# Reordering of the squared-sum, gate-matmul and y-split schedules across ACT, DVE and PE in a two-layer decoder trunk

A Trainium2 kernel in raw Bass, reviewed for correctness before it was run.

## The reference

~~~python
import math
import jax, jax.numpy as jnp
from jax import lax
import numpy as np
D_MODEL = 1024
BATCH = 1
SEQ = 512
DEPTH = 2
DEC_BATCH = 8
DEC_SEQ = 1
PAST_LEN = 4096
PAGE_SIZE = 128
MIX_W = D_MODEL
W_A = MIX_W // 2
W_B = MIX_W - W_A
H_A = 8
HD_A = W_A // H_A
H_B = 8
HD_B = W_B // H_B
CHUNK = 128
CONV_W = 4
C_RG = 8.0
D_FF = 2816
PLE_DIM = 256
IN_W = 2 * W_A + 2 * W_B
EPS = 1e-6
kernel_name = "hymba_gmlp_rglru_macaron_decoder_step"
def rms_norm(x, g):
    xf = x.astype(jnp.float32)
    y = xf * lax.rsqrt(jnp.mean(xf * xf, axis=-1, keepdims=True) + EPS)
    return (y * g.astype(jnp.float32)).astype(x.dtype)
def layer_norm(x, g, b):
    xf = x.astype(jnp.float32)
    mu = jnp.mean(xf, axis=-1, keepdims=True)
    xc = xf - mu
    y = xc * lax.rsqrt(jnp.mean(xc * xc, axis=-1, keepdims=True) + EPS)
    return (y * g.astype(jnp.float32) + b.astype(jnp.float32)).astype(x.dtype)
def swiglu(x, wg, wu, wd):
    return (jax.nn.silu(x @ wg) * (x @ wu)) @ wd
def chunk_spatial_gate(v, w_s, b_s):
    B, L, _ = v.shape
    n = -(-L // CHUNK)
    vp = jnp.pad(v, ((0, 0), (0, n * CHUNK - L), (0, 0)))
    vc = vp.reshape(B, n, CHUNK, H_A, HD_A)
    mask = jnp.tril(jnp.ones((CHUNK, CHUNK), dtype=bool))
    w = jnp.where(mask[None], w_s, jnp.zeros_like(w_s))
    s = jnp.einsum('hij,bnjhd->bnihd', w, vc) + b_s.T[None, None, :, :, None]
    return s.reshape(B, n * CHUNK, W_A)[:, :L]
def causal_conv(x, buf, w, b):
    L = x.shape[1]
    xp = jnp.concatenate([buf.astype(x.dtype), x], axis=1)
    y = b
    for k in range(CONV_W):
        y = y + xp[:, k:k + L] * w[k]
    return y, xp[:, -(CONV_W - 1):]
def block_diag(x, w, b):
    B, L, _ = x.shape
    xh = x.reshape(B, L, H_B, HD_B)
    return jnp.einsum('blhi,hij->blhj', xh, w).reshape(B, L, W_B) + b
def rg_lru(x, h0, w_r, b_r, w_i, b_i, lam):
    xf = x.astype(jnp.float32)
    r = jax.nn.sigmoid(block_diag(xf, w_r.astype(jnp.float32), b_r.astype(jnp.float32)))
    i = jax.nn.sigmoid(block_diag(xf, w_i.astype(jnp.float32), b_i.astype(jnp.float32)))
    log_a = -C_RG * r * jax.nn.softplus(-lam.astype(jnp.float32))
    a = jnp.exp(log_a)
    u = jnp.sqrt(jnp.maximum(-jnp.expm1(2.0 * log_a), 0.0)) * (i * xf)
    def step(h, inp):
        a_t, u_t = inp
        h = a_t * h + u_t
        return h, h
    hT, hs = lax.scan(step, h0.astype(jnp.float32), (jnp.swapaxes(a, 0, 1), jnp.swapaxes(u, 0, 1)))
    return jnp.swapaxes(hs, 0, 1).astype(x.dtype), hT.astype(h0.dtype)
def hybrid_mix(h, buf, h0, w_in, ln_v_g, ln_v_b, w_s, b_s, conv_w, conv_b,
               w_r, b_r, w_i, b_i, lam, w_out):
    z = h @ w_in
    u = jax.nn.gelu(z[..., :W_A])
    v = layer_norm(jax.nn.gelu(z[..., W_A:2 * W_A]), ln_v_g, ln_v_b)
    xr = z[..., 2 * W_A:2 * W_A + W_B]
    gt = z[..., 2 * W_A + W_B:]
    y_a = u * chunk_spatial_gate(v, w_s, b_s)
    xc, new_buf = causal_conv(xr, buf, conv_w, conv_b)
    yr, hT = rg_lru(xc, h0, w_r, b_r, w_i, b_i, lam)
    y_b = yr * jax.nn.gelu(gt)
    out = jnp.concatenate([y_a, y_b], axis=-1) @ w_out
    return out, v, new_buf, hT
def setup_inputs(seed: int = 0) -> dict:
    key = jax.random.key(seed)
    ks = iter(jax.random.split(key, 48))
    f32 = jnp.float32
    def nrm(shape, scale):
        return jax.random.normal(next(ks), shape, f32) * scale
    def gain(shape):
        return 1.0 + 0.05 * jax.random.normal(next(ks), shape, f32)
    x_prompt = nrm((BATCH, SEQ, D_MODEL), 1.0)
    x_sample = nrm((DEC_BATCH, DEC_SEQ, D_MODEL), 1.0)
    state_h = nrm((DEPTH, DEC_BATCH, W_B), 0.5)
    state_conv = nrm((DEPTH, DEC_BATCH, CONV_W - 1, W_B), 1.0)
    p_prompt = nrm((DEPTH, BATCH, SEQ, PLE_DIM), 1.0)
    p_sample = nrm((DEPTH, DEC_BATCH, DEC_SEQ, PLE_DIM), 1.0)
    u_a = jax.random.uniform(next(ks), (DEPTH, W_B), f32, minval=0.9, maxval=0.999)
    a0 = u_a ** (1.0 / C_RG)
    lam = jnp.log(a0) - jnp.log1p(-a0)
    return {
        "x_prompt": x_prompt, "x_sample": x_sample,
        "state_h": state_h, "state_conv": state_conv,
        "p_prompt": p_prompt, "p_sample": p_sample,
        "n_ffn1": gain((DEPTH, D_MODEL)),
        "w_ffn1_gate": nrm((DEPTH, D_MODEL, D_FF), D_MODEL ** -0.5),
        "w_ffn1_up": nrm((DEPTH, D_MODEL, D_FF), D_MODEL ** -0.5),
        "w_ffn1_down": nrm((DEPTH, D_FF, D_MODEL), D_FF ** -0.5),
        "n_mix": gain((DEPTH, D_MODEL)),
        "w_in": nrm((DEPTH, D_MODEL, IN_W), D_MODEL ** -0.5),
        "ln_v_g": gain((DEPTH, W_A)),
        "ln_v_b": nrm((DEPTH, W_A), 0.02),
        "w_s": nrm((DEPTH, H_A, CHUNK, CHUNK), CHUNK ** -0.5),
        "b_s": gain((DEPTH, H_A, CHUNK)),
        "conv_w": nrm((DEPTH, CONV_W, W_B), CONV_W ** -0.5),
        "conv_b": nrm((DEPTH, W_B), 0.02),
        "w_r": nrm((DEPTH, H_B, HD_B, HD_B), HD_B ** -0.5),
        "b_r": nrm((DEPTH, W_B), 0.02),
        "w_i": nrm((DEPTH, H_B, HD_B, HD_B), HD_B ** -0.5),
        "b_i": nrm((DEPTH, W_B), 0.02),
        "lam": lam,
        "w_out": nrm((DEPTH, MIX_W, D_MODEL), MIX_W ** -0.5),
        "n_ffn2": gain((DEPTH, D_MODEL)),
        "w_ffn2_gate": nrm((DEPTH, D_MODEL, D_FF), D_MODEL ** -0.5),
        "w_ffn2_up": nrm((DEPTH, D_MODEL, D_FF), D_MODEL ** -0.5),
        "w_ffn2_down": nrm((DEPTH, D_FF, D_MODEL), D_FF ** -0.5),
        "n_ple": gain((DEPTH, D_MODEL)),
        "w_ple_gate": nrm((DEPTH, D_MODEL, D_MODEL), D_MODEL ** -0.5),
        "w_ple_proj": nrm((DEPTH, PLE_DIM, D_MODEL), PLE_DIM ** -0.5),
        "n_final": gain((D_MODEL,)),
    }
def reference(x_prompt, x_sample, state_h, state_conv, p_prompt, p_sample,
              n_ffn1, w_ffn1_gate, w_ffn1_up, w_ffn1_down,
              n_mix, w_in, ln_v_g, ln_v_b, w_s, b_s, conv_w, conv_b,
              w_r, b_r, w_i, b_i, lam, w_out,
              n_ffn2, w_ffn2_gate, w_ffn2_up, w_ffn2_down,
              n_ple, w_ple_gate, w_ple_proj, n_final):
    B = x_prompt.shape[0]
    xp, xs = x_prompt, x_sample
    buf_p0 = jnp.zeros((B, CONV_W - 1, W_B), x_prompt.dtype)
    h_p0 = jnp.zeros((B, W_B), state_h.dtype)
    hp_out, cp_out, hs_out, cs_out, vs_out = [], [], [], [], []
    for i in range(DEPTH):
        def layer(x, p, buf, h0):
            x = x + 0.5 * swiglu(rms_norm(x, n_ffn1[i]), w_ffn1_gate[i], w_ffn1_up[i], w_ffn1_down[i])
            mix, v, new_buf, hT = hybrid_mix(
                rms_norm(x, n_mix[i]), buf, h0, w_in[i], ln_v_g[i], ln_v_b[i], w_s[i], b_s[i],
                conv_w[i], conv_b[i], w_r[i], b_r[i], w_i[i], b_i[i], lam[i], w_out[i])
            x = x + mix
            x = x + 0.5 * swiglu(rms_norm(x, n_ffn2[i]), w_ffn2_gate[i], w_ffn2_up[i], w_ffn2_down[i])
            gate = jax.nn.sigmoid(rms_norm(x, n_ple[i]) @ w_ple_gate[i])
            x = x + gate * (p @ w_ple_proj[i])
            return x, v, new_buf, hT
        xp, _, cbuf_p, hT_p = layer(xp, p_prompt[i], buf_p0, h_p0)
        xs, v_s, cbuf_s, hT_s = layer(xs, p_sample[i], state_conv[i], state_h[i])
        hp_out.append(hT_p)
        cp_out.append(cbuf_p)
        hs_out.append(hT_s)
        cs_out.append(cbuf_s)
        vs_out.append(v_s)
    y_prompt = rms_norm(xp, n_final)
    y_sample = rms_norm(xs, n_final)
    state_h_prompt = jnp.stack(hp_out)
    state_conv_prompt = jnp.stack(cp_out)
    state_h_sample = jnp.stack(hs_out)
    state_conv_sample = jnp.stack(cs_out)
    chunk_v_sample = jnp.stack(vs_out)
    return (y_prompt, y_sample, state_h_prompt, state_conv_prompt, state_h_sample, state_conv_sample, chunk_v_sample)
_drawn_inputs = setup_inputs
def setup_inputs(seed=0):
    import zlib
    import numpy as np
    out = dict(_drawn_inputs(seed))
    spreads = {}
    factors = {'ln_v_b': 2.88, 'b_r': 8.0, 'b_i': 7.075, 'n_ffn2': 2.68, 'n_ple': 19.723}
    for name, (base, spread) in spreads.items():
        noise = np.random.default_rng([zlib.crc32(name.encode()), seed]).standard_normal(out[name].shape)
        drawn = base * np.exp(spread * noise) if base else spread * noise
        out[name] = __import__('jax').numpy.asarray(drawn.astype(out[name].dtype))
    for name, factor in factors.items():
        out[name] = (out[name] * factor).astype(out[name].dtype)
    return out
~~~

## The kernel before

This version passed the check below.

Parts that the change does not touch are left out, as marked.

~~~python
from contextlib import ExitStack
import concourse.bass as bass
from concourse import mybir
F32 = mybir.dt.float32
F32R = mybir.dt.float32r
ALU = mybir.AluOpType
ACT = mybir.ActivationFunctionType
P = 128
DEPTH, SEQ, NSAMP, DM, DFF, PLE = 2, 512, 8, 1024, 2816, 256
WA = WB = 512
CONV = 4
CHUNK = 128
HD = 64
TOK = SEQ + NSAMP
HALF = TOK // 2
XT = DM // P
MT = WA // P
NCH = SEQ // CHUNK
EPS = 1e-6
LRU_C = 8.0
FFN_CHUNKS = (8, 8, 6)
assert sum(FFN_CHUNKS) * P == DFF
SLOTS = 4
UNIT = 8 * P
AHEAD = 3
V_AFTER = 3
FFN_UNITS = sum(2 * t + XT for t in FFN_CHUNKS)
U_F1 = 0
U_XR = U_F1 + FFN_UNITS
U_GT = U_XR + MT
U_V = U_GT + V_AFTER
U_U = U_GT + 2 * MT
U_OUT = U_U + MT
U_F2 = U_OUT + XT
U_PP = U_F2 + FFN_UNITS
U_PG = U_PP + XT // 2
UNITS = U_PG + XT
TOTAL = DEPTH * UNITS
G_F1 = 0
G_XR = G_F1 + FFN_UNITS
G_GT = G_XR + MT
G_U = G_GT + MT
G_OUT = G_U + MT
G_F2 = G_OUT + XT
G_PP = G_F2 + FFN_UNITS
G_PG = G_PP + XT // 2
GROUPS = G_PG + XT
HT0 = sum(FFN_CHUNKS)
HT = 2 * HT0 + XT
Y_ORDER = (MT, MT + 1, 0, MT + 2, 1, MT + 3, 2, 3)
FS_MIX = 2 * MT
FS = 2 * HT0 + FS_MIX + XT
def gate_unit(m):
    return U_GT + m if m < V_AFTER else U_V + MT + m - V_AFTER
V_G = 0
V_GF = V_G + DEPTH * 4 * XT
V_LAM = V_GF + XT
V_BR = V_LAM + DEPTH * MT
V_BI = V_BR + DEPTH * MT
V_CW = V_BI + DEPTH * MT
V_CB = V_CW + DEPTH * MT * CONV
V_W00 = V_CB + DEPTH * MT
V_B00 = V_W00 + DEPTH * MT
V_LG = V_B00 + DEPTH * MT
V_LB = V_LG + DEPTH * MT
NV = V_LB + DEPTH * MT
S_H, S_C, S_HS, S_CS = 0, 1, 4, 4 + NSAMP
NS = S_CS + 3 * NSAMP
# ... lines 69 to 71 left out
def trunk(nc, weights, x_in, p_in, vecs_in, ln_in, bs_in, ws_in, bd_in, sc_in, sh_in,
          y_out, st_out, v_out):
    ctx = ExitStack()
    with ctx:
        def sb(name, shape, dt=F32):
            return ctx.enter_context(nc.sbuf_tensor(name, shape, dt))
        def sem(name):
            return ctx.enter_context(nc.semaphore(name))
# ... lines 80 to 108 left out
        XRW = TOK + CONV - 1
# ... lines 110 to 119 left out
        SUMS = XT - 1
        VN = 2 * (NCH + 1) + 1 + (NCH + 1)
        def vn_tile(t):
            return 2 * (NCH + 1) + 1 + t + 1
        Y_DVE = XT - 2
        CS_STEPS = 2 * CONV - 1
        LAM_STEPS = 25
# ... lines 127 to 134 left out
        main = [ctx.enter_context(nc.psum_tensor(f"main{i}", [P, 2, 512], F32)) for i in range(2)]
        aux = [ctx.enter_context(nc.psum_tensor(f"aux{i}", [P, 2, 512], F32)) for i in range(2)]
# ... lines 137 to 206 left out
        def gain(stat, o):
            return vecs[:, V_G + stat * XT + o:V_G + stat * XT + o + 1]
        def vec(base, layer, m):
            c = base + layer * MT + m
            return vecs[:, c:c + 1]
        def used(n):
            if isinstance(n, int) and U_PP <= n % UNITS < U_PG:
                return 2 * PLE
            return UNIT
        def sums(eng, stat):
            for o in range(1, XT - 1 if stat == 4 * DEPTH else XT):
                n = stat * XT + o
                eng.wait_ge(sq_s, n + 1)
                if o == 1:
                    if stat:
                        eng.wait_ge(st1, stat)
                    eng.tensor_tensor(rs_sum, sq(n - 1), sq(n), ALU.add).then_inc(ssum_s, 1)
                else:
                    eng.wait_ge(ssum_s, stat * SUMS + o - 1)
                    eng.tensor_tensor(rs_sum, rs_sum, sq(n), ALU.add).then_inc(ssum_s, 1)
        block = ctx.enter_context(nc.Block())
        @block.sync
        def _(sp):
            sp.dma_start(vecs[:, :], vecs_in).then_inc(vec_s, 16)
            sp.dma_start(raw[:, 0, :], weights[0, :, :]).then_inc(raw_in[0], 16)
            for o in range(XT):
                sp.dma_start(x[:, o, :], x_in[:, o, :]).then_inc(x_in_s[o], 16)
            for n in range(1, SLOTS):
                sp.dma_start(raw[:, n, :], weights[n, :, :]).then_inc(raw_in[n], 16)
# ... lines 236 to 252 left out
        def _(pool):
# ... lines 254 to 262 left out
            def load_layer(l):
                if l > 0:
                    pool.wait_ge(hlo, HT * l - HT + HT0 + XT)
                    pool.wait_ge(sg_ev, 2 * MT * l)
                    pool.wait_ge(stc, MT * 2 * l)
# ... lines 268 to 272 left out
                pool.dma_start(sh0[:, :, :].rearrange("p m b -> p (m b)"), sh_in[l]).then_inc(par_s, 16)
                for q in range(2):
                    for j in range(2):
                        pool.dma_start(bd[HD * j:HD * j + HD, q, :, HD * j:HD * j + HD],
                                       bd_in[l, j, q]).then_inc(par_s, 16)
                pool.wait_ge(par_s, 9 * 16 * (l + 1))
                pool.affine_select(out=ws[:, :, :], in_=ws[:, :, :], compare_op=ALU.is_ge, fill=0.0,
                                   base=0, pattern=[[0, 2 * MT], [1, CHUNK]],
                                   channel_multiplier=-1).then_inc(mask_s, 1)
            def conv_states(l):
                for m in range(MT):
                    c = l * MT + m
                    pool.wait_ge(evac, l * GROUPS + G_XR + m + 1)
                    xs = xr[:, m % 2, SEQ + CONV - 1:XRW]
                    def cw(k):
                        return vecs[:, V_CW + c * CONV + k:V_CW + c * CONV + k + 1]
                    pool.tensor_scalar(xc[:, m, SEQ:TOK], sconv[:, m, 0, :], cw(0), vec(V_CB, l, m),
                                       ALU.mult, ALU.add).then_inc(cs_s, 1)
                    for k in range(1, CONV):
                        pool.wait_ge(cs_s, c * CS_STEPS + 2 * k - 1)
                        pool.tensor_scalar(tap, sconv[:, m, k, :] if k < CONV - 1 else xs, cw(k), None,
                                           ALU.mult).then_inc(cs_s, 1)
                        pool.wait_ge(cs_s, c * CS_STEPS + 2 * k)
                        pool.tensor_tensor(xc[:, m, SEQ:TOK], xc[:, m, SEQ:TOK], tap, ALU.add).then_inc(cs_s, 1)
                    pool.tensor_copy(states[:, l, m, S_C:S_C + 3], xr[:, m % 2, SEQ:SEQ + 3]).then_inc(pst, 1)
                    pool.tensor_copy(states[:, l, m, S_CS:S_CS + 2 * NSAMP],
                                     sconv[:, m, 1:3, :].rearrange("p k b -> p (k b)")).then_inc(pst, 1)
                    pool.tensor_copy(states[:, l, m, S_CS + 2 * NSAMP:NS],
                                     xr[:, m % 2, SEQ + 3:SEQ + 3 + NSAMP]).then_inc(pst, 1)
            load_layer(0)
            for l in range(DEPTH):
                sums(pool, 4 * l + 1)
                conv_states(l)
                S = slice(P - 32, P)
                pool.wait_ge(vn, VN * l + vn_tile(NCH))
                pool.tensor_tensor(ln[S, 0, :], vt[S, NCH, :], ln[S, 0, :], ALU.mult).then_inc(vp, 1)
                pool.wait_ge(vp, 2 * l + 1)
                pool.tensor_tensor(ln[S, 0, :], ln[S, 0, :], ln[S, 1, :], ALU.add).then_inc(vp, 1)
                pool.wait_ge(vp, 2 * l + 2)
                pool.dma_start(v_out[l, :, :], ln[P - NSAMP:P, 0, :]).then_inc(v_st, 16)
                pool.wait_ge(v_st, 16 * (l + 1))
                pool.wait_ge(sg, MT * (l + 1))
                pool.dma_start(praw, p_in[l]).then_inc(p_s, 16)
                sums(pool, 4 * l + 2)
                if l + 1 < DEPTH:
                    load_layer(l + 1)
                sums(pool, 4 * l + 3)
                sums(pool, 4 * l + 4)
            pool.wait_ge(rb_s, 4 * DEPTH + 1)
            for o in range(Y_DVE, XT):
                pool.wait_ge(yg, o + 1)
                pool.tensor_tensor(x[:, o, :], proj[:, o, :], rstd_b[:, :], ALU.mult).then_inc(y_p, 1)
        @block.tensor
        def _(pe):
            def acc(ps, s, kts, hi, lo, order=None, k_wait=None, stop=None, mids=None, col0=0):
                order = order or range(kts)
                order = list(order)
                for a, k in enumerate(order):
                    if k_wait is not None:
                        k_wait(a)
                    w = slice(col0 + k * P, col0 + (k + 1) * P)
# ... lines 334 to 342 left out
            def free_main(G, first_after_v=0, layer=0):
                if first_after_v == 1:
                    pe.wait_ge(evac, G)
                elif first_after_v == 2:
                    pe.wait_ge(v_ev, (NCH + 1) * (layer + 1))
                else:
                    if not (isinstance(G, int) and G < 2):
                        pe.wait_ge(evac, G - 1)
            def stat1(stat):
                if stat == 0:
                    pe.wait_ge(const_s, 7)
                final = stat == 4 * DEPTH
                pe.wait_ge(ssum_s, SUMS * (stat + 1) - (1 if final else 0))
                for q in range(2):
                    last = pe.matmul(aux[1][:, q, 0:HALF], ones[:, :], rs_sum[:, q * HALF:(q + 1) * HALF],
                                     start=True, stop=not final)
                if final:
                    pe.wait_ge(sq_s, XT * (stat + 1))
                    for q in range(2):
                        last = pe.matmul(aux[1][:, q, 0:HALF], ones[:, :], sq(XT - 1)[:, q * HALF:(q + 1) * HALF],
                                         start=False, stop=True)
                last.then_inc(st1, 1)
            def ffn(l, which, u0, g0):
                stat = 4 * l + 2 * which
                n, G, h = l * UNITS + u0, l * GROUPS + g0, l * HT + which * (HT0 + XT)
                for c, tiles in enumerate(FFN_CHUNKS):
                    def up(n, G, par, first=False):
                        for j in range(2 * 2):
                            weights_in(n + j)
                            free_main(G + j)
                            kw, mids = None, None
                            if first and j == 0:
                                kw = lambda a: pe.wait_ge(xlo, XT * stat + a + 1)
                            if first and j == (stat == 0):
                                mids = {6: lambda: stat1(stat)}
                            acc(main[(par + j) % 2], j, XT, *xparts(l), k_wait=kw,
                                mids=mids).then_inc(unit, 1)
                    par = main_slot(G)
                    start = 0
                    if c == 0:
                        up(n, G, par, True)
                        start = 1
                    with pe.Fori(start, tiles // 2) as i:
                        up(i * 4 + n, i * 4 + G, par)
                    n, G, h = n + 2 * tiles, G + 2 * tiles, h + tiles
                    with pe.Fori(0, 2) as i:
                        for j in range(4):
# ... lines 390 to 392 left out
                            if j == 0:
                                kw = lambda a: pe.wait_ge(hlo, h - tiles + a + 1)
                            acc(main[(par + j) % 2], j, tiles, *hparts(l), k_wait=kw).then_inc(unit, 1)
                    n, G = n + XT, G + XT
            def lru_gates(l, m):
                pe.wait_ge(conv_s, (CONV - 1) * (l * MT + m + 1))
                pe.wait_ge(cs_s, CS_STEPS * (l * MT + m + 1))
# ... lines 400 to 410 left out
            for l in range(DEPTH):
                N, G0 = l * UNITS, l * GROUPS
                x_hi, x_lo = xparts(l)
                ffn(l, 0, U_F1, G_F1)
                stat = 4 * l + 1
                for m in range(MT):
                    n, G = N + U_XR + m, G0 + G_XR + m
                    weights_in(n)
                    free_main(G)
                    kw, mids = None, None
                    if m == 0:
                        kw = lambda a: pe.wait_ge(xlo, XT * stat + a + 1)
                        mids = {6: lambda: stat1(stat)}
                    if m == 3:
                        mids = {6: lambda: lru_gates(l, 0)}
                    acc(main[main_slot(G)], m, XT, x_hi, x_lo, k_wait=kw, mids=mids).then_inc(unit, 1)
                    if m == 1:
                        pe.wait_ge(rb_s, stat + 1)
                        for t in range(NCH + 1):
                            c = t * P if t < NCH else TOK - P
                            last = pe.matmul(aux[0][:, 0, t:t + 1], rstd_b[:, c:c + P], ident[:, 0:1],
                                             start=True, stop=True)
# ... lines 433 to 435 left out
                            for j in range(2):
                                last = pe.matmul(aux[0][HD * j:HD * (j + 1), 1, t * CHUNK:(t + 1) * CHUNK],
                                                 ones[:, 0:HD], ws[:, 2 * t + j, :], start=True, stop=True)
                        last.then_inc(rsum, 1)
                def output_gate(m):
                    n, G = N + gate_unit(m), G0 + G_GT + m
                    weights_in(n)
                    free_main(G, first_after_v=m - V_AFTER + 1 if m >= V_AFTER else 0, layer=l)
                    acc(main[main_slot(G)], n % SLOTS, XT, x_hi, x_lo,
                        mids={4: lambda: lru_gates(l, m + 1)} if m < V_AFTER else None).then_inc(unit, 1)
                for m in range(V_AFTER):
                    output_gate(m)
                pe.wait_ge(ri_ev, 2 * MT * (l + 1))
                pe.wait_ge(evac, G0 + G_GT + V_AFTER - 1)
                vs = main[main_slot(G0 + G_GT + V_AFTER) ^ 1][:, 0, :]
                for u in range(MT):
                    weights_in(N + U_V + u)
                    for kk in range(2):
                        k = 2 * u + kk
                        for b, (ww, xx) in enumerate(((w_hi, x_hi), (w_hi, x_lo), (w_lo, x_hi))):
                            for t in range(NCH + 1):
                                c = t * P if t < NCH else TOK - P
                                last = pe.matmul(vbank[t] if t < NCH else vs, xx[:, k, c:c + P],
                                                 ww[:, (U_V + u) % SLOTS, kk * WA:(kk + 1) * WA],
                                                 start=(k == 0 and b == 0), stop=(k == XT - 1 and b == 2))
                    last.then_inc(unit, 1)
                for m in range(V_AFTER, MT):
                    output_gate(m)
                for m in range(MT):
                    n, G = N + U_U + m, G0 + G_U + m
                    weights_in(n)
                    free_main(G, first_after_v=MT - V_AFTER + m + 1, layer=l)
                    acc(main[main_slot(G)], m, XT, x_hi, x_lo).then_inc(unit, 1)
                    if m == 0:
                        pe.wait_ge(vn, VN * l + vn_tile(NCH))
# ... lines 471 to 491 left out
                for u in range(4):
# ... lines 493 to 498 left out
                    if u % 2:
                        pe.wait_ge(evac, G0 + G_PP + u - 1)
                    for o in range(2):
                        last = acc((main if u % 2 else aux)[o if not u % 2 else (main_slot(G0 + G_PP) + o) % 2],
                                   n % SLOTS, 2, pe_hi, pe_lo, col0=2 * P * o)
                    last.then_inc(unit, 1)
                pe.wait_ge(pp_ev, 4 * l + 4)
                stat1(stat)
                n, G = N + U_PG, G0 + G_PG
                for j in range(XT):
                    weights_in(n + j)
                    free_main(G + j)
                    acc(main[main_slot(G + j)], j % SLOTS, XT, x_hi, x_lo,
                        k_wait=(lambda a: pe.wait_ge(xlo, XT * stat + a + 1)) if j == 0 else None).then_inc(unit, 1)
            stat1(4 * DEPTH)
        @block.scalar
        def _(act):
            def hi(n, s, wait_used=True):
                if isinstance(n, int) and n >= TOTAL:
                    return
                act.wait_ge(raw_in[s], (n + (SLOTS - s)) * (16 // SLOTS))
                if wait_used and n >= SLOTS:
                    act.wait_ge(unit, n - (SLOTS - 1))
                c = used(n)
                act.activation(w_hi[:, s, 0:c], raw[:, s, 0:c], ACT.Copy).then_inc(whi, 1)
            def prep(stat, o, wait, ready=None):
                n = stat * XT + o
                wait()
                if 0 < stat < 4 * DEPTH:
                    act.activation(xparts(stat // 4)[0][:, o, :], x[:, o, :], ACT.Copy,
                                   scale=gain(stat, o)).then_inc(xhi, 1)
                if o >= 2:
                    act.wait_ge(ssum_s, stat * SUMS + max(1, o - 2))
                act.activation(sq(n), x[:, o, :], ACT.Square).then_inc(sq_s, 1)
                if stat == 4 * DEPTH:
                    act.activation(proj[:, o, :], x[:, o, :], ACT.Copy,
                                   scale=vecs[:, V_GF + o:V_GF + o + 1]).then_inc(yg, 1)
            tables = [0]
            def table(func):
                if tables[0]:
                    act.wait_ge(table_s, tables[0])
                act.activation(scratch, eps, func).then_inc(table_s, 1)
                tables[0] += 1
            def root(stat):
                act.wait_ge(st1, stat + 1)
                act.activation(halves(rstd_b[:, :]), pair(aux[1]), ACT.Sqrt, scale=1.0 / DM, bias=eps).then_inc(std_s, 1)
            def function(G, func, src, dst):
                act.wait_ge(evac, G + 1)
                act.activation(dst, src, func).then_inc(f_s, 1)
            def split_hi(l, count, k):
                act.wait_ge(hf_s, count)
                act.activation(hparts(l)[0][:, bass.ds(k, 1), :], tmp[:, 3:4, :], ACT.Copy).then_inc(hhi, 1)
            def ffn(l, which, u0, g0):
                stat = 4 * l + 2 * which
                n, G, h = l * UNITS + u0, l * GROUPS + g0, l * HT + which * (HT0 + XT)
                root(stat)
                for c, tiles in enumerate(FFN_CHUNKS):
# ... lines 556 to 558 left out
                            hi(i * 4 + (n + 2 * j + AHEAD), (2 * j + AHEAD) % 4, False)
                            split_hi(l, i * 2 + (h + j + 1), i * 2 + j)
                            hi(i * 4 + (n + 2 * j + 1 + AHEAD), (2 * j + 1 + AHEAD) % 4, False)
                    n, G, h = n + 2 * tiles, G + 2 * tiles + XT, h + tiles
                    if l == 0 and which == 0 and c == 0:
                        act.wait_ge(lamv, 1)
                        act.activation(lt[:, 1, :], lt[:, 0, :], ACT.Exp).then_inc(lama, 1)
                    for o in range(XT):
                        if c == 2:
                            prep(stat + 1, o, lambda: act.wait_ge(evac, l * GROUPS + g0 + FFN_UNITS - XT + o + 1))
                        hi(n + o + AHEAD, (o + AHEAD) % 4)
                    n += XT
            act.wait_ge(const_s, 7)
            table(ACT.Copy)
            act.wait_ge(vec_s, 16)
            hi(0, 0)
            for o in range(XT):
                act.wait_ge(x_in_s[o], 16)
                act.activation(parts[0][0][:, o, :], x[:, o, :], ACT.Copy, scale=gain(0, o)).then_inc(xhi, 1)
            hi(1, 1)
            for o in range(XT):
                prep(0, o, lambda: None)
            hi(2, 2)
            for l in range(DEPTH):
                N, G0 = l * UNITS, l * GROUPS
                ffn(l, 0, U_F1, G_F1)
                root(4 * l + 1)
                def lru_sigmoids(m):
                    c = l * MT + m
                    act.wait_ge(ri, c + 1)
                    act.activation(halves(T(m)), pair(aux[0]), ACT.Sigmoid, bias=vec(V_BR, l, m)).then_inc(ri_ev, 1)
                    if m >= 2:
                        act.wait_ge(ix_s, c - 1)
                    act.activation(halves(sq(m)), pair(aux[1]), ACT.Sigmoid, bias=vec(V_BI, l, m)).then_inc(ri_ev, 1)
                def cut_y(count, src, k):
                    act.wait_ge(hf_s, count)
                    act.activation(hparts(l)[0][:, k, :], src, ACT.Copy).then_inc(hhi, 1)
                for m in range(MT):
                    act.wait_ge(evac, G0 + G_XR + m + 1)
                    c = l * MT + m
                    act.activation(xc[:, m, 0:SEQ], xr[:, m % 2, 0:SEQ], ACT.Identity, bias=vec(V_CB, l, m),
                                   scale=vecs[:, V_CW + c * CONV:V_CW + c * CONV + 1]).then_inc(ca_s, 1)
                    hi(N + U_XR + m + AHEAD, (U_XR + m + AHEAD) % SLOTS, False)
                for m in range(V_AFTER):
                    lru_sigmoids(m)
                    hi(N + gate_unit(m) + AHEAD, (gate_unit(m) + AHEAD) % SLOTS)
                lru_sigmoids(MT - 1)
                if l == 0:
                    act.wait_ge(lamv, LAM_STEPS)
                act.wait_ge(ri_ev, 2 * MT * (l + 1))
                for m in range(MT):
                    c = l * MT + m
                    if m == 2:
# ... lines 612 to 615 left out
                for m in range(MT):
                    act.wait_ge(lw, 3 * (l * MT + m + 1))
                    act.activation(lru[m], lru[m], ACT.Sqrt).then_inc(lr, 1)
                hi(N + U_V + AHEAD + 1, (U_V + AHEAD + 1) % SLOTS)
                hi(N + U_V + AHEAD + 2, (U_V + AHEAD + 2) % SLOTS)
                table(ACT.Gelu_apprx_tanh)
                act.wait_ge(rt_s, l + 1)
                act.wait_ge(unit, N + U_V + MT)
                vs = main[main_slot(G0 + G_GT + V_AFTER) ^ 1][:, 0, :]
                for t in range(NCH + 1):
# ... lines 626 to 630 left out
                act.activation(vstd, mv[:, :, 1], ACT.Sqrt, bias=eps).then_inc(va, 1)
                for m in range(V_AFTER):
                    function(G0 + G_GT + m, ACT.Gelu_apprx_tanh, gt[:, m, :], gt[:, m, :])
                hi(N + U_U + 2, (U_U + 2) % SLOTS)
                for m in range(V_AFTER, MT):
                    function(G0 + G_GT + m, ACT.Gelu_apprx_tanh, gt[:, m, :], gt[:, m, :])
                for a, k in enumerate(Y_ORDER):
                    if k < MT:
                        function(G0 + G_U + k, ACT.Gelu_apprx_tanh, T(0), T(1))
                    cut_y(l * HT + HT0 + a + 1, T(3) if k < MT else lru[k - MT], k)
                    if k < MT:
                        hi(N + U_U + k + AHEAD, (k + AHEAD) % 4)
                table(ACT.Sqrt)
                for o in range(XT):
                    prep(4 * l + 2, o, lambda: act.wait_ge(evac, G0 + G_OUT + o + 1))
                    hi(N + U_OUT + o + AHEAD, (o + AHEAD) % 4)
                act.wait_ge(p_s, 16 * (l + 1))
                act.activation(pe_hi[:, :, :].rearrange("p a b -> p (a b)"),
                               praw.rearrange("p a b -> p (a b)"), ACT.Copy).then_inc(p_a, 1)
                ffn(l, 1, U_F2, G_F2)
                for u in range(4):
                    hi(N + U_PP + u + AHEAD, (u + AHEAD) % 4)
                    if u % 2 == 0:
                        act.wait_ge(unit, N + U_PP + u + 1)
                        for o in range(2):
                            act.activation(halves(proj[:, 2 * u + o, :]), pair(aux[o]), ACT.Copy).then_inc(pp_ev, 1)
                root(4 * l + 3)
                for o in range(XT):
                    function(G0 + G_PG + o, ACT.Sigmoid, T(0), T(1))
                    if o < XT - 1:
                        hi(N + U_PG + o + AHEAD, (o + AHEAD) % 4)
                    else:
                        table(ACT.Sqrt)
                    prep(4 * l + 4, o, lambda: act.wait_ge(x_new, l * XT + o + 1))
                hi(N + U_PG + XT - 1 + AHEAD, (XT - 1 + AHEAD) % 4)
            root(4 * DEPTH)
        @block.vector
        def _(dve):
            def lo(n, s):
                if isinstance(n, int) and n >= TOTAL:
                    return
                dve.wait_ge(whi, n + 1)
                c = used(n)
                dve.tensor_tensor(w_lo[:, s, 0:c], raw[:, s, 0:c], w_hi[:, s, 0:c], ALU.subtract).then_inc(wlo, 1)
            def x_lo(stat, o):
                dve.wait_ge(xhi, stat * XT + o + 1)
                hi_, lo_ = xparts(stat // 4)
                dve.scalar_tensor_tensor(lo_[:, o, :], x[:, o, :], gain(stat, o), hi_[:, o, :],
                                         ALU.mult, ALU.subtract).then_inc(xlo, 1)
            def rstd(stat):
                dve.wait_ge(std_s, stat + 1)
                dve.reciprocal(rstd_b[:, :], rstd_b[:, :]).then_inc(rb_s, 1)
                dve.wait_ge(rb_s, stat + 1)
            def scaled(dst, g, sem_, u=None):
                dve.tensor_tensor(halves(dst), pair(main[g]), halves(rstd_b[:, :]), ALU.mult).then_inc(sem_, 1)
            def split_lo(l, count, k):
                dve.wait_ge(hhi, count)
                hi_, lo_ = hparts(l)
                dve.tensor_tensor(lo_[:, bass.ds(k, 1), :], tmp[:, 3:4, :], hi_[:, bass.ds(k, 1), :],
                                  ALU.subtract).then_inc(hlo, 1)
            def softplus():
                step = [0]
# ... lines 693 to 696 left out
                L = vecs[:, V_LAM:V_LAM + DEPTH * MT]
# ... lines 698 to 713 left out
            def ffn(l, which, u0, g0):
# ... lines 715 to 718 left out
                for c, tiles in enumerate(FFN_CHUNKS):
                    with dve.Fori(0, tiles // 2) as i:
                        for j in range(2):
                            dve.wait_ge(unit, i * 4 + (n + 2 * j + 1))
                            dve.tensor_tensor(halves(T(0)), pair(main[par]), halves(rstd_b[:, :]), ALU.mult).then_inc(evac, 1)
                            dve.wait_ge(evac, i * 4 + (G + 2 * j + 1))
                            lo(i * 4 + (n + 2 * j + AHEAD), (2 * j + AHEAD) % 4)
                            dve.wait_ge(unit, i * 4 + (n + 2 * j + 2))
                            dve.tensor_tensor(halves(T(2)), pair(main[1 - par]), halves(rstd_b[:, :]), ALU.mult).then_inc(evac, 1)
                            dve.wait_ge(evac, i * 4 + (G + 2 * j + 2))
                            dve.wait_ge(f_s, i * 2 + (g + j + 1))
                            dve.tensor_tensor(T(3), T(1), T(2), ALU.mult).then_inc(hf_s, 1)
# ... lines 731 to 735 left out
                    for o in range(XT):
                        dve.wait_ge(unit, n + o + 1)
                        dve.scalar_tensor_tensor(halves(x[:, o, :]), pair(main[(par + o) % 2]), 0.5,
                                                 halves(x[:, o, :]), ALU.mult, ALU.add).then_inc(evac, 1)
                        if c == 2:
                            x_lo(stat + 1, o)
                        lo(n + o + AHEAD, (o + AHEAD) % 4)
                    n, G = n + XT, G + XT
            dve.wait_ge(vec_s, 16)
            lo(0, 0)
            for o in range(XT):
                dve.wait_ge(x_in_s[o], 16)
                x_lo(0, o)
            lo(1, 1)
            sums(dve, 0)
            lo(2, 2)
            dve.wait_ge(const_s, 7)
            for l in range(DEPTH):
                N, G0 = l * UNITS, l * GROUPS
                ffn(l, 0, U_F1, G_F1)
                rstd(4 * l + 1)
                def step(ins, sem_, count):
                    ins.then_inc(sem_, 1)
                    dve.wait_ge(sem_, count)
                def conv(m):
                    c, b = l * MT + m, m % 2
# ... lines 762 to 767 left out
                def i_x(m):
                    c = l * MT + m
                    dve.wait_ge(ri_ev, 2 * c + 2)
                    dve.tensor_tensor(xc[:, m, :], sq(m), xc[:, m, :], ALU.mult).then_inc(ix_s, 1)
                dve.wait_ge(par_s, 9 * 16 * (l + 1))
                for m in range(MT):
                    c = l * MT + m
                    b = m % 2
                    dve.wait_ge(unit, N + U_XR + m + 1)
                    if c >= 2:
                        dve.wait_ge(pst, 3 * (c - 1))
# ... lines 779 to 802 left out
                for m in range(MT):
# ... lines 804 to 813 left out
                    dve.tensor_copy(states[:, l, m, S_H:S_H + 1], lru[m][:, SEQ - 1:SEQ]).then_inc(stc, 1)
                    dve.tensor_copy(states[:, l, m, S_HS:S_HS + NSAMP], lru[m][:, SEQ:TOK]).then_inc(stc, 1)
                    if m % 2:
                        n = U_V + AHEAD + m // 2
                        lo(N + n, n % SLOTS)
                lo(N + U_V + AHEAD + 2, (U_V + AHEAD + 2) % SLOTS)
                vdone = [VN * l]
                def vstep(ins, wait=True):
                    vdone[0] += 1
                    ins.then_inc(vn, 1)
                    if wait:
                        dve.wait_ge(vn, vdone[0])
                for t in range(NCH + 1):
# ... lines 827 to 830 left out
                dve.wait_ge(va, l + 1)
                vstep(dve.reciprocal(vrstd, vstd))
                for t in range(NCH + 1):
                    vstep(dve.tensor_scalar(vt[:, t, :], vt[:, t, :], mv[:, t, 0:1], vrstd[:, t:t + 1],
                                            ALU.subtract, ALU.mult), wait=False)
                for m in range(V_AFTER, MT):
                    dve.wait_ge(unit, N + gate_unit(m) + 1)
                    scaled(gt[:, m, :], main_slot(G0 + G_GT + m), evac)
                lo(N + U_U + 2, (U_U + 2) % SLOTS)
                def recurrent(m, count):
                    dve.wait_ge(f_s, l * FS + HT0 + m + 1)
                    dve.tensor_tensor(lru[m], lru[m], gt[:, m, :], ALU.mult).then_inc(hf_s, 1)
                    dve.wait_ge(hhi, count)
                    hi_, lo_ = hparts(l)
                    dve.tensor_tensor(lo_[:, MT + m, :], lru[m], hi_[:, MT + m, :], ALU.subtract).then_inc(hlo, 1)
                def spatial(m, count):
                    c = l * MT + m
                    dve.wait_ge(unit, N + U_U + m + 1)
                    scaled(T(0), main_slot(G0 + G_U + m), evac)
                    dve.wait_ge(sg, c + 1)
                    dve.scalar_tensor_tensor(T(2)[:, 0:SEQ].rearrange("p (n i) -> p n i", n=NCH),
                                             aux[m % 2][:, 0, :].rearrange("p (n i) -> p n i", n=NCH), vec(V_LG, l, m),
                                             bs[:, m:m + 1, :].broadcast_to([P, NCH, CHUNK]),
                                             ALU.mult, ALU.add).then_inc(sg_ev, 1)
                    step(dve.tensor_scalar(T(2)[:, SEQ:TOK], aux[m % 2][:, 1, 0:NSAMP], vec(V_LG, l, m),
                                           vec(V_LB, l, m), ALU.mult, ALU.add), vfm, c + 1)
                    step(dve.tensor_scalar(T(2)[:, SEQ:TOK], T(2)[:, SEQ:TOK], vec(V_W00, l, m), vec(V_B00, l, m),
                                           ALU.mult, ALU.add), sg_ev, 2 * c + 2)
                    dve.wait_ge(f_s, l * FS + HT0 + MT + m + 1)
                    dve.tensor_tensor(T(3), T(1), T(2), ALU.mult).then_inc(hf_s, 1)
                    split_lo(l, count, m)
                    lo(N + U_U + m + AHEAD, (m + AHEAD) % SLOTS)
                for a, k in enumerate(Y_ORDER):
                    if k < MT:
                        spatial(k, l * HT + HT0 + a + 1)
                    else:
                        recurrent(k - MT, l * HT + HT0 + a + 1)
                for o in range(XT):
                    dve.wait_ge(unit, N + U_OUT + o + 1)
                    dve.tensor_tensor(halves(x[:, o, :]), pair(main[main_slot(G0 + G_OUT + o)]),
                                      halves(x[:, o, :]), ALU.add).then_inc(evac, 1)
                    x_lo(4 * l + 2, o)
                    lo(N + U_OUT + o + AHEAD, (o + AHEAD) % 4)
                dve.wait_ge(p_a, l + 1)
                dve.tensor_tensor(pe_lo[:, :, :].rearrange("p a b -> p (a b)"), praw.rearrange("p a b -> p (a b)"),
                                  pe_hi[:, :, :].rearrange("p a b -> p (a b)"), ALU.subtract).then_inc(p_v, 1)
                ffn(l, 1, U_F2, G_F2)
                for u in range(4):
                    dve.wait_ge(unit, N + U_PP + u + 1)
                    for o in range(2 if u % 2 else 0):
                        dve.tensor_copy(halves(proj[:, 2 * u + o, :]),
                                        pair(main[(main_slot(G0 + G_PP) + o) % 2])).then_inc(evac, 1)
                    lo(N + U_PP + u + AHEAD, (u + AHEAD) % SLOTS)
                rstd(4 * l + 3)
                dve.wait_ge(pp_ev, 4 * (l + 1))
                for o in range(XT):
                    dve.wait_ge(unit, N + U_PG + o + 1)
                    scaled(T(0), main_slot(G0 + G_PG + o), evac)
                    if o and l + 1 < DEPTH:
# ... lines 890 to 945 left out
def kernel(**inputs):
# ... lines 947 to 981 left out
    for name in arrays:
        args.append(nc.dram_tensor(name + "_dram", arrays[name].shape, F32, kind="ExternalInput").ap())
    for name, shape in outs.items():
        args.append(nc.dram_tensor(name + "_out", shape, F32, kind="ExternalOutput").ap())
# ... lines 986 to 996 left out
~~~

## The change

The change shortens stalls without altering the arithmetic. At start-up the squares and sums for the first norm begin while the inputs are still arriving, and statistics and LRU-gate matmuls move to other points inside the projection groups. ACT loads the sigmoid table early and prepares the next weight half before cutting y. DVE spreads its recurrent products and low-half subtractions through the spatial-gate loop, so that most waits on ACT are covered by other work.

~~~diff
--- before.py
+++ after.py
@@ -212,19 +212,18 @@
         def used(n):
             if isinstance(n, int) and U_PP <= n % UNITS < U_PG:
                 return 2 * PLE
             return UNIT
-        def sums(eng, stat):
-            for o in range(1, XT - 1 if stat == 4 * DEPTH else XT):
-                n = stat * XT + o
-                eng.wait_ge(sq_s, n + 1)
-                if o == 1:
-                    if stat:
-                        eng.wait_ge(st1, stat)
-                    eng.tensor_tensor(rs_sum, sq(n - 1), sq(n), ALU.add).then_inc(ssum_s, 1)
-                else:
-                    eng.wait_ge(ssum_s, stat * SUMS + o - 1)
-                    eng.tensor_tensor(rs_sum, rs_sum, sq(n), ALU.add).then_inc(ssum_s, 1)
+        def add_square(eng, stat, o):
+            n = stat * XT + o
+            eng.wait_ge(sq_s, n + 1)
+            if o == 1:
+                if stat:
+                    eng.wait_ge(st1, stat)
+                eng.tensor_tensor(rs_sum, sq(n - 1), sq(n), ALU.add).then_inc(ssum_s, 1)
+            else:
+                eng.wait_ge(ssum_s, stat * SUMS + o - 1)
+                eng.tensor_tensor(rs_sum, rs_sum, sq(n), ALU.add).then_inc(ssum_s, 1)
         block = ctx.enter_context(nc.Block())
         @block.sync
         def _(sp):
             sp.dma_start(vecs[:, :], vecs_in).then_inc(vec_s, 16)
@@ -278,8 +277,11 @@
                 pool.wait_ge(par_s, 9 * 16 * (l + 1))
                 pool.affine_select(out=ws[:, :, :], in_=ws[:, :, :], compare_op=ALU.is_ge, fill=0.0,
                                    base=0, pattern=[[0, 2 * MT], [1, CHUNK]],
                                    channel_multiplier=-1).then_inc(mask_s, 1)
+            def sums(stat):
+                for o in range(1, XT - 1 if stat == 4 * DEPTH else XT):
+                    add_square(pool, stat, o)
             def conv_states(l):
                 for m in range(MT):
                     c = l * MT + m
                     pool.wait_ge(evac, l * GROUPS + G_XR + m + 1)
@@ -300,9 +302,9 @@
                     pool.tensor_copy(states[:, l, m, S_CS + 2 * NSAMP:NS],
                                      xr[:, m % 2, SEQ + 3:SEQ + 3 + NSAMP]).then_inc(pst, 1)
             load_layer(0)
             for l in range(DEPTH):
-                sums(pool, 4 * l + 1)
+                sums(4 * l + 1)
                 conv_states(l)
                 S = slice(P - 32, P)
                 pool.wait_ge(vn, VN * l + vn_tile(NCH))
                 pool.tensor_tensor(ln[S, 0, :], vt[S, NCH, :], ln[S, 0, :], ALU.mult).then_inc(vp, 1)
@@ -312,13 +314,13 @@
                 pool.dma_start(v_out[l, :, :], ln[P - NSAMP:P, 0, :]).then_inc(v_st, 16)
                 pool.wait_ge(v_st, 16 * (l + 1))
                 pool.wait_ge(sg, MT * (l + 1))
                 pool.dma_start(praw, p_in[l]).then_inc(p_s, 16)
-                sums(pool, 4 * l + 2)
+                sums(4 * l + 2)
                 if l + 1 < DEPTH:
                     load_layer(l + 1)
-                sums(pool, 4 * l + 3)
-                sums(pool, 4 * l + 4)
+                sums(4 * l + 3)
+                sums(4 * l + 4)
             pool.wait_ge(rb_s, 4 * DEPTH + 1)
             for o in range(Y_DVE, XT):
                 pool.wait_ge(yg, o + 1)
                 pool.tensor_tensor(x[:, o, :], proj[:, o, :], rstd_b[:, :], ALU.mult).then_inc(y_p, 1)
@@ -373,9 +375,9 @@
                             kw, mids = None, None
                             if first and j == 0:
                                 kw = lambda a: pe.wait_ge(xlo, XT * stat + a + 1)
                             if first and j == (stat == 0):
-                                mids = {6: lambda: stat1(stat)}
+                                mids = {7 if stat else 2: lambda: stat1(stat)}
                             acc(main[(par + j) % 2], j, XT, *xparts(l), k_wait=kw,
                                 mids=mids).then_inc(unit, 1)
                     par = main_slot(G)
                     start = 0
@@ -419,9 +421,9 @@
                     free_main(G)
                     kw, mids = None, None
                     if m == 0:
                         kw = lambda a: pe.wait_ge(xlo, XT * stat + a + 1)
-                        mids = {6: lambda: stat1(stat)}
+                        mids = {7: lambda: stat1(stat)}
                     if m == 3:
                         mids = {6: lambda: lru_gates(l, 0)}
                     acc(main[main_slot(G)], m, XT, x_hi, x_lo, k_wait=kw, mids=mids).then_inc(unit, 1)
                     if m == 1:
@@ -441,9 +443,9 @@
                     n, G = N + gate_unit(m), G0 + G_GT + m
                     weights_in(n)
                     free_main(G, first_after_v=m - V_AFTER + 1 if m >= V_AFTER else 0, layer=l)
                     acc(main[main_slot(G)], n % SLOTS, XT, x_hi, x_lo,
-                        mids={4: lambda: lru_gates(l, m + 1)} if m < V_AFTER else None).then_inc(unit, 1)
+                        mids={6: lambda: lru_gates(l, m + 1)} if m < V_AFTER else None).then_inc(unit, 1)
                 for m in range(V_AFTER):
                     output_gate(m)
                 pe.wait_ge(ri_ev, 2 * MT * (l + 1))
                 pe.wait_ge(evac, G0 + G_GT + V_AFTER - 1)
@@ -520,11 +522,10 @@
                 if wait_used and n >= SLOTS:
                     act.wait_ge(unit, n - (SLOTS - 1))
                 c = used(n)
                 act.activation(w_hi[:, s, 0:c], raw[:, s, 0:c], ACT.Copy).then_inc(whi, 1)
-            def prep(stat, o, wait, ready=None):
+            def prep(stat, o):
                 n = stat * XT + o
-                wait()
                 if 0 < stat < 4 * DEPTH:
                     act.activation(xparts(stat // 4)[0][:, o, :], x[:, o, :], ACT.Copy,
                                    scale=gain(stat, o)).then_inc(xhi, 1)
                 if o >= 2:
@@ -564,9 +565,10 @@
                         act.wait_ge(lamv, 1)
                         act.activation(lt[:, 1, :], lt[:, 0, :], ACT.Exp).then_inc(lama, 1)
                     for o in range(XT):
                         if c == 2:
-                            prep(stat + 1, o, lambda: act.wait_ge(evac, l * GROUPS + g0 + FFN_UNITS - XT + o + 1))
+                            act.wait_ge(evac, l * GROUPS + g0 + FFN_UNITS - XT + o + 1)
+                            prep(stat + 1, o)
                         hi(n + o + AHEAD, (o + AHEAD) % 4)
                     n += XT
             act.wait_ge(const_s, 7)
             table(ACT.Copy)
@@ -574,11 +576,13 @@
             hi(0, 0)
             for o in range(XT):
                 act.wait_ge(x_in_s[o], 16)
                 act.activation(parts[0][0][:, o, :], x[:, o, :], ACT.Copy, scale=gain(0, o)).then_inc(xhi, 1)
+                if o >= XT // 2:
+                    prep(0, o - XT // 2)
             hi(1, 1)
-            for o in range(XT):
-                prep(0, o, lambda: None)
+            for o in range(XT // 2, XT):
+                prep(0, o)
             hi(2, 2)
             for l in range(DEPTH):
                 N, G0 = l * UNITS, l * GROUPS
                 ffn(l, 0, U_F1, G_F1)
@@ -598,8 +602,10 @@
                     c = l * MT + m
                     act.activation(xc[:, m, 0:SEQ], xr[:, m % 2, 0:SEQ], ACT.Identity, bias=vec(V_CB, l, m),
                                    scale=vecs[:, V_CW + c * CONV:V_CW + c * CONV + 1]).then_inc(ca_s, 1)
                     hi(N + U_XR + m + AHEAD, (U_XR + m + AHEAD) % SLOTS, False)
+                    if m == 2:
+                        table(ACT.Sigmoid)
                 for m in range(V_AFTER):
                     lru_sigmoids(m)
                     hi(N + gate_unit(m) + AHEAD, (gate_unit(m) + AHEAD) % SLOTS)
                 lru_sigmoids(MT - 1)
@@ -636,14 +642,14 @@
                     function(G0 + G_GT + m, ACT.Gelu_apprx_tanh, gt[:, m, :], gt[:, m, :])
                 for a, k in enumerate(Y_ORDER):
                     if k < MT:
                         function(G0 + G_U + k, ACT.Gelu_apprx_tanh, T(0), T(1))
+                        hi(N + U_U + k + AHEAD, (k + AHEAD) % 4)
                     cut_y(l * HT + HT0 + a + 1, T(3) if k < MT else lru[k - MT], k)
-                    if k < MT:
-                        hi(N + U_U + k + AHEAD, (k + AHEAD) % 4)
                 table(ACT.Sqrt)
                 for o in range(XT):
-                    prep(4 * l + 2, o, lambda: act.wait_ge(evac, G0 + G_OUT + o + 1))
+                    act.wait_ge(evac, G0 + G_OUT + o + 1)
+                    prep(4 * l + 2, o)
                     hi(N + U_OUT + o + AHEAD, (o + AHEAD) % 4)
                 act.wait_ge(p_s, 16 * (l + 1))
                 act.activation(pe_hi[:, :, :].rearrange("p a b -> p (a b)"),
                                praw.rearrange("p a b -> p (a b)"), ACT.Copy).then_inc(p_a, 1)
@@ -660,9 +666,10 @@
                     if o < XT - 1:
                         hi(N + U_PG + o + AHEAD, (o + AHEAD) % 4)
                     else:
                         table(ACT.Sqrt)
-                    prep(4 * l + 4, o, lambda: act.wait_ge(x_new, l * XT + o + 1))
+                    act.wait_ge(x_new, l * XT + o + 1)
+                    prep(4 * l + 4, o)
                 hi(N + U_PG + XT - 1 + AHEAD, (XT - 1 + AHEAD) % 4)
             root(4 * DEPTH)
         @block.vector
         def _(dve):
@@ -745,10 +752,13 @@
             lo(0, 0)
             for o in range(XT):
                 dve.wait_ge(x_in_s[o], 16)
                 x_lo(0, o)
+                if o > XT // 2:
+                    add_square(dve, 0, o - XT // 2)
             lo(1, 1)
-            sums(dve, 0)
+            for o in range(XT // 2, XT):
+                add_square(dve, 0, o)
             lo(2, 2)
             dve.wait_ge(const_s, 7)
             for l in range(DEPTH):
                 N, G0 = l * UNITS, l * GROUPS
@@ -836,18 +846,25 @@
                 for m in range(V_AFTER, MT):
                     dve.wait_ge(unit, N + gate_unit(m) + 1)
                     scaled(gt[:, m, :], main_slot(G0 + G_GT + m), evac)
                 lo(N + U_U + 2, (U_U + 2) % SLOTS)
-                def recurrent(m, count):
+                def recurrent(m):
                     dve.wait_ge(f_s, l * FS + HT0 + m + 1)
                     dve.tensor_tensor(lru[m], lru[m], gt[:, m, :], ALU.mult).then_inc(hf_s, 1)
-                    dve.wait_ge(hhi, count)
+                def y_lo(k, src):
+                    dve.wait_ge(hhi, l * HT + HT0 + Y_ORDER.index(k) + 1)
                     hi_, lo_ = hparts(l)
-                    dve.tensor_tensor(lo_[:, MT + m, :], lru[m], hi_[:, MT + m, :], ALU.subtract).then_inc(hlo, 1)
-                def spatial(m, count):
+                    dve.tensor_tensor(lo_[:, k, :], src, hi_[:, k, :], ALU.subtract).then_inc(hlo, 1)
+                recurrent(0)
+                recurrent(1)
+                y_lo(MT, lru[0])
+                y_lo(MT + 1, lru[1])
+                for m in range(MT):
                     c = l * MT + m
                     dve.wait_ge(unit, N + U_U + m + 1)
                     scaled(T(0), main_slot(G0 + G_U + m), evac)
+                    if m in (1, 2):
+                        y_lo(MT + m + 1, lru[m + 1])
                     dve.wait_ge(sg, c + 1)
                     dve.scalar_tensor_tensor(T(2)[:, 0:SEQ].rearrange("p (n i) -> p n i", n=NCH),
                                              aux[m % 2][:, 0, :].rearrange("p (n i) -> p n i", n=NCH), vec(V_LG, l, m),
                                              bs[:, m:m + 1, :].broadcast_to([P, NCH, CHUNK]),
@@ -857,15 +874,14 @@
                     step(dve.tensor_scalar(T(2)[:, SEQ:TOK], T(2)[:, SEQ:TOK], vec(V_W00, l, m), vec(V_B00, l, m),
                                            ALU.mult, ALU.add), sg_ev, 2 * c + 2)
                     dve.wait_ge(f_s, l * FS + HT0 + MT + m + 1)
                     dve.tensor_tensor(T(3), T(1), T(2), ALU.mult).then_inc(hf_s, 1)
-                    split_lo(l, count, m)
-                    lo(N + U_U + m + AHEAD, (m + AHEAD) % SLOTS)
-                for a, k in enumerate(Y_ORDER):
-                    if k < MT:
-                        spatial(k, l * HT + HT0 + a + 1)
-                    else:
-                        recurrent(k - MT, l * HT + HT0 + a + 1)
+                    if m < 2:
+                        recurrent(m + 2)
+                    if m < MT - 1:
+                        lo(N + U_U + m + AHEAD, (m + AHEAD) % SLOTS)
+                    y_lo(m, T(3))
+                lo(N + U_U + MT - 1 + AHEAD, (MT - 1 + AHEAD) % SLOTS)
                 for o in range(XT):
                     dve.wait_ge(unit, N + U_OUT + o + 1)
                     dve.tensor_tensor(halves(x[:, o, :]), pair(main[main_slot(G0 + G_OUT + o)]),
                                       halves(x[:, o, :]), ALU.add).then_inc(evac, 1)
~~~

## The check

The check is the build for the chip, then a run in the instruction-level simulator with its race detector on. The run must end, and the outputs must be finite and agree with the reference within bounds. The ways it can end:

A. it passes
B. a data race: two accesses to the same memory (SBUF, PSUM or DRAM) that nothing orders, a PSUM bank conflict among them
C. a semaphore race: a wait that different increments can meet, or an increment or clear that is not ordered with a wait and can change what the wait sees
D. deadlock or hang: instructions wait on each other for ever, whether the build finds the cycle, the simulator stops, or the run times out
E. NaN or inf turns up in an output or on the way
F. wrong values: finite, but they differ from the reference by more than the check allows
G. a read of memory that was never written or still holds another tile's data, or an access out of bounds
H. the build refuses the kernel: no space, an operand or instruction that the hardware rules do not allow, or a check of the builder such as low-precision accumulation
I. the chip stops the program with an error

## The review, before the run

**Y split (`hf_s`, `hhi`, `hlo`): the place that deserves the least trust.** ACT still walks `Y_ORDER = (4, 5, 0, 6, 1, 7, 2, 3)` and waits for `hf_s` at base+1 to base+8.
- DVE now increments `hf_s` in this order: `recurrent(0)`, `recurrent(1)`, T(3) of m=0, `recurrent(2)`, T(3) of m=1, `recurrent(3)`, T(3) of m=2, T(3) of m=3. As k values that is 4, 5, 0, 6, 1, 7, 2, 3, which matches.
- `y_lo` runs as 4, 5, 0, then 6 (inside m=1), 1, then 7 (inside m=2), 2, 3. `hlo` therefore also counts in `Y_ORDER`, and its total is still 8 per layer.
- `y_lo` waits for `Y_ORDER.index(k) + 1`, giving 1, 2, 3, 4, 5, 6, 7, 8 along that order.

**Cycles in that loop.**
- `y_lo(6)` needs ACT past `function(0)`, `hi(U_U+3)`, `cut_y(0)` and `cut_y(6)`. These need evac of U0 and `hf_s` base+4, both issued in m=0.
- `y_lo(7)` needs `function(1)`, whose evac is the `scaled(T(0), ...)` just before it in m=1, and `recurrent(3)`, also in m=1.
- No wait points forward.

**T tiles.**
- T(0) is rewritten in m+1 only after `f_s >= l * FS + HT0 + MT + m + 1`, so the Gelu has read it.
- T(1) is rewritten after ACT's own `cut_y(m)`, which waited for the T(3) product.
- T(2) and T(3) are rewritten after `y_lo(m)` waited on `hhi`. DVE's own read of T(3) precedes the `vfm` and `sg_ev` step waits of the next trip.
- lru[2] and lru[3] were already live across T writes in the old order, so the later `y_lo` adds no alias with T.

**Same-engine read after write.** The Trainium skill's "VectorE: DVE Perf Modes" says that the drain does not make this safe. `y_lo(MT)` reads the product of `recurrent(0)` only after `hhi`, which follows `hf_s`. Each later `add_square` waits on `ssum_s`.

**Weights.**
- `hi(U_U+k+3)` now precedes `cut_y`. It waits for `unit >= N+U_U+k`, already met because `function` waited for evac of U_k.
- Its raw slot needs `lo(U_U+k-1)`, and for k=3 that is `lo(U_U+2)`, issued before the loop.
- DVE's `lo` still runs in unit order: +3, +4, +5 inside the loop, +6 after it.

**Start-up sums.**
- ACT runs `prep(0, 0..3)` during o=4..7. `prep(2)` and `prep(3)` need `ssum_s >= 1`, from DVE's `add_square(1)` at o=5. That needs xhi 6 and sq_s 2, both already issued.
- `prep(4)` to `prep(7)` need 2, 3, 4, 5. `add_square(2)` and `(3)` precede `lo(1,1)`, which needs only `hi(1,1)`, issued after `prep(3)`. The rest alternate.
- With two square slots, as the `ix_s` reuse wait suggests, sq(o) overwrites sq(o-2) only after its add.
- x tiles have been waited for by ACT itself before squaring.

**PE positions.**
- `{7 if stat else 2: ...}` puts `stat1(0)` early in unit 1. It waits for seven sums, and neither ACT nor DVE needs PE to produce them.
- The later stats move from 6 to 7 and LRU gates from 4 to 6. Only matmuls of the same group, whose operands and bank are already granted, cross them.
- `stat1` writes aux[1], not the open main bank.

**Other edits.** `table(ACT.Sigmoid)` is outside any `Fori`, waits on its own count and writes only `scratch`. The `prep` waits are hoisted with the same values. `sums(stat)` still covers stats 1 to 8 on Pool, and stat 0 gets adds 1 to 7 on DVE. Operand shapes in `add_square` and `y_lo` are [P, TOK]. The arithmetic and its order are unchanged, so numerics stay.

**Remaining doubt.** Aliases and the body of `acc` are in lines left out.

A 89%, B 4%, C 1%, D 3%, E 0.5%, F 1%, G 0.5%, H 0.8%, I 0.2%

Forecast: A

## The result

The version passed the check.

## Why

The run passed. The explanation below comes from the printed code, since no earlier try and no run with a part left out is shown.

**Start-up.** ACT now squares tiles inside the input loop.
- In that loop `prep(0, 2)` (trip o=6) waits for `ssum_s` 1. The copy that raises `xhi` to 8 (trip o=7) stands after it.
- DVE issues the first add under `if o > XT // 2:`, so at o=5, after `x_lo(0, 5)`. That needs `xhi` 6 and `sq_s` 2, and ACT has issued both by the end of its own trip o=5.
- `range(XT // 2, XT)` supplies adds 4 to 7 after adds 1 to 3, so `ssum_s` reaches the 7 that `stat1(0)` waits for.

A slip (not run) would have been to leave all adds after the DVE input loop. In DVE order the first add would then follow `x_lo(0, 7)`, which waits for `xhi` 8. In ACT order that increment follows `prep(0, 2)`, which waits for the first add. Neither could go on.

**The y split.** ACT counts `hf_s` along `Y_ORDER = (MT, MT + 1, 0, MT + 2, 1, MT + 3, 2, 3)`.
- DVE raises it by recurrent 0 and 1, product 0, recurrent 2, product 1, recurrent 3, and products 2 and 3. The line `recurrent(m + 2)` sits after the T(3) product, so the third increment is product 0, as ACT's third cut expects.
- `y_lo` waits at `Y_ORDER.index(k) + 1` and runs in the same order, so `hlo` keeps its meaning and its total of eight.
- Had `recurrent(m + 2)` stood before the product (not run), the third increment would have come from lru[2]. ACT's `cut_y` of T(3) could then have passed in the first two trips while T(3) still held an earlier value, in the second trip the preceding tile.

**T tiles.** From the second trip of the spatial loop on, T(0) is rewritten after the `f_s` wait of the trip before. T(1) is rewritten by ACT only after `cut_y(m)`, which waited for the product that read it. T(3) is rewritten after `y_lo(m)` waited for ACT's cut.

**Weights.**
- `hi(N + U_U + k + AHEAD, ...)` needs `unit` at N+U_U+k. The evacuation that `function` waited for already implies that.
- DVE's `lo` for U_U+3 to U_U+5 falls inside the trips and U_U+6 after the loop, so unit order is unchanged.

**PE.** Moving `stat1` from place 6 to 7 crosses matmuls and, in the groups that carry `k_wait`, one `xlo` wait. That increment depends on ACT's scaled copy and DVE's subtract, and neither needs this `stat1`. In `output_gate` no `k_wait` is passed, so 4 to 6 crosses matmuls and no such wait, as far as the printed part of `acc` shows. `stat1(0)` at place 2 of unit 1 needs the seven sums, which need nothing from PE.

**Not settled.** The rest of `acc`, the tile aliases (`T`, `sq`, `lru`) and the remainder of `lru_gates` are in lines left out. The pass shows that they do no harm here, but not by which line. Nothing shown tells whether the new order is faster.

## On a chip

No run on a chip is shown. The Trainium skill's PSUM page says that two engines in one bank and quadrant at once raise an error and can return wrong data. The printed waits give no sign of that.

## The review in hindsight

The review forecast A, and that was right. The deciding step was writing out both sequences as numbers: DVE's `hf_s` order 4, 5, 0, 6, 1, 7, 2, 3 against ACT's `Y_ORDER`, then checking that each `y_lo` wait points back to something already issued. The start-up trace with `xhi` 6 and `sq_s` 2 closed another possible cycle.

There is one small flaw. For the moved statistics it says "Only matmuls of the same group, whose operands and bank are already granted, cross them." In groups with `kw = lambda a: pe.wait_ge(xlo, XT * stat + a + 1)`, an `xlo` wait is crossed as well, so not every operand was granted yet. The conclusion holds because `xlo` does not depend on that `stat1`, but this had to be argued. The two-slot reading of `sq` was inferred and marked as such, which was fair with the definition left out.

## What to carry to other kernels

When one semaphore counts increments from several kinds of work, write the producer's order beside the consumer's after any reordering: the totals can agree while a wait is met by the wrong increment. When work is hoisted into a loop on one engine, hoist its partner on the other engine too, and check that no wait now stands before an increment that the partner needs first. When a step moves inside a matmul group, list the waits it crosses as well as the matmuls.
